# A change to a kernel

A Trainium2 kernel in Tile for eight cores. Each change is traced through the code before it is run; then its result is given, and at the end why.

## The inputs

From the reference program:

~~~python
D_MODEL = 1024
BATCH = 1
SEQ = 512
DEPTH = 2
N_A = DEPTH // 2
N_B = DEPTH - N_A
N_HEADS = 16
HEAD_DIM = D_MODEL // N_HEADS
CONV_W = 3
D_FF = 2816
Q_BLOCK = 128
EPS = 1e-6
kernel_name = "yoco_shortconv_fox_hybrid"
_drawn_inputs = setup_float32
def setup_float32(seed: int = 0) -> dict:
    key = jax.random.key(0)
    ks = jax.random.split(key, 17)
    f32 = jnp.float32
    out_scale = (2 * DEPTH) ** -0.5
    def nrm(k, shape, scale):
        return jax.random.normal(k, shape, f32) * scale
    def gain(k, shape):
        return 1.0 + 0.02 * jax.random.normal(k, shape, f32)
    x = nrm(ks[0], (BATCH, SEQ, D_MODEL), 1.0)
    attn_norm = gain(ks[1], (DEPTH, D_MODEL))
    ffn_norm = gain(ks[2], (DEPTH, D_MODEL))
    a_w_in = nrm(ks[3], (N_A, D_MODEL, 3 * D_MODEL), D_MODEL ** -0.5)
    a_conv = nrm(ks[4], (N_A, CONV_W, D_MODEL), CONV_W ** -0.5)
    a_w_out = nrm(ks[5], (N_A, D_MODEL, D_MODEL), out_scale * D_MODEL ** -0.5)
    kv_norm = gain(ks[6], (D_MODEL,))
    w_kvf = jnp.concatenate([
        nrm(ks[7], (D_MODEL, 2 * D_MODEL), D_MODEL ** -0.5),
        nrm(ks[8], (D_MODEL, N_HEADS), 0.1 * D_MODEL ** -0.5),
    ], axis=1)
    b_f = jax.random.uniform(ks[9], (N_HEADS,), f32, 1.0, 6.0)
    k_norm = gain(ks[10], (HEAD_DIM,))
    b_w_qg = nrm(ks[11], (N_B, D_MODEL, 2 * D_MODEL), D_MODEL ** -0.5)
    q_norm = gain(ks[12], (N_B, HEAD_DIM))
    b_w_out = nrm(ks[13], (N_B, D_MODEL, D_MODEL), out_scale * D_MODEL ** -0.5)
    ffn_w_up = nrm(ks[14], (DEPTH, D_MODEL, 2 * D_FF), D_MODEL ** -0.5)
    ffn_conv = nrm(ks[15], (DEPTH, CONV_W, D_FF), CONV_W ** -0.5)
    ffn_w_down = nrm(ks[16], (DEPTH, D_FF, D_MODEL), out_scale * D_FF ** -0.5)
    return {"x": x, "attn_norm": attn_norm, "ffn_norm": ffn_norm,
            "a_w_in": a_w_in, "a_conv": a_conv, "a_w_out": a_w_out,
            "kv_norm": kv_norm, "w_kvf": w_kvf, "b_f": b_f, "k_norm": k_norm,
            "b_w_qg": b_w_qg, "q_norm": q_norm, "b_w_out": b_w_out,
            "ffn_w_up": ffn_w_up, "ffn_conv": ffn_conv, "ffn_w_down": ffn_w_down}
def setup_float32(seed=0):
    import zlib
    import numpy as np
    out = dict(_drawn_inputs(seed))
    spreads = {}
    factors = {'attn_norm': 3.323,
     'ffn_norm': 5.113,
     'kv_norm': 25.968,
     'k_norm': 24.21,
     'q_norm': 29.185}
    for name, (base, spread) in spreads.items():
        noise = np.random.default_rng([zlib.crc32(name.encode()), seed]).standard_normal(out[name].shape)
        drawn = base * np.exp(spread * noise) if base else spread * noise
        out[name] = __import__('jax').numpy.asarray(drawn.astype(out[name].dtype))
    for name, factor in factors.items():
        out[name] = (out[name] * factor).astype(out[name].dtype)
    return out
def setup_inputs():
    return {k: jnp.asarray(v).astype(jnp.bfloat16) for k, v in setup_float32(0).items()}
~~~

## The kernel

This version passes the check below.

~~~python
import concourse.bass as bass
from concourse import mybir
F32 = mybir.dt.float32
F16 = mybir.dt.float16
BF16 = mybir.dt.bfloat16
ACT = mybir.ActivationFunctionType
OP = mybir.AluOpType
AX = mybir.AxisListType
P = 128
S = 512
D = 1024
K = 8
C = 2
CS = S // C
NB = S // P
BC = CS // P
DFF = 2816
HF = DFF // 8
JT = [118, 117, 117]
EPS = 1e-6
NEG = -1e30
QR = 66
ALL = ("core_a", "core_b", "hbm")
GROUPS = [list(range(8))]
ORDER = [
    32, 0, 15, 4, 21, 22, 25, 35, 27, 37, 36, 23, 29, 17, 26, 38, 1, 5, 28, 33, 30, 31, 39, 34,
    18, 2, 6, 16, 3, 7, 24, 19, 9, 20, 10, 13, 40, 11, 14, 124, 12, 8, 41, 42, 43, 44, 58, 59,
    60, 46, 61, 45, 62, 64, 262, 47, 63, 48, 50, 65, 66, 49, 67, 51, 52, 56, 54, 263, 68, 55, 264, 70,
    73, 57, 69, 72, 228, 71, 231, 53, 232, 230, 233, 229, 265, 227, 226, 74, 75, 77, 87, 78, 79, 76, 80, 81,
    86, 82, 83, 84, 96, 85, 89, 97, 90, 88, 91, 98, 92, 99, 93, 94, 95, 100, 102, 104, 101, 103, 105, 106,
    107, 108, 109, 112, 111, 110, 115, 132, 127, 118, 128, 113, 129, 146, 114, 119, 130, 133, 120, 131, 121, 125, 122, 123,
    134, 147, 126, 148, 135, 149, 136, 156, 137, 166, 138, 167, 150, 181, 139, 158, 151, 159, 168, 172, 140, 152, 160, 141,
    142, 144, 153, 143, 161, 169, 171, 145, 240, 170, 238, 235, 162, 237, 241, 239, 157, 154, 173, 155, 183, 116, 174, 117,
    221, 163, 184, 182, 175, 164, 191, 176, 165, 219, 177, 185, 212, 223, 192, 178, 186, 215, 213, 193, 187, 179, 194, 242,
    188, 222, 198, 208, 204, 195, 180, 205, 189, 243, 214, 196, 217, 190, 207, 236, 224, 197, 225, 244, 220, 216, 218, 234,
    209, 199, 201, 252, 200, 245, 247, 246, 206, 253, 248, 203, 210, 202, 249, 254, 211, 250, 251, 267, 268, 269, 271, 270,
    257, 255, 258, 272, 266, 256, 259, 295, 285, 260, 273, 275, 261, 274, 284, 278, 276, 277, 354, 293, 279, 355, 283, 280,
    357, 294, 287, 353, 296, 298, 356, 288, 308, 286, 307, 289, 281, 301, 282, 316, 297, 358, 302, 317, 299, 303, 300, 306,
    290, 373, 359, 371, 310, 304, 382, 291, 292, 305, 360, 311, 362, 312, 361, 309, 363, 370, 369, 398, 380, 364, 381, 365,
    366, 313, 383, 395, 319, 374, 314, 385, 318, 322, 396, 367, 375, 388, 368, 323, 376, 315, 384, 389, 329, 372, 386, 390,
    405, 336, 320, 387, 377, 406, 330, 394, 321, 339, 399, 379, 391, 378, 335, 393, 324, 327, 340, 400, 397, 326, 392, 328,
    401, 346, 325, 337, 407, 402, 347, 338, 409, 331, 404, 408, 403, 341, 410, 344, 332, 343, 412, 333, 345, 342, 428, 334,
    413, 418, 348, 430, 411, 419, 429, 415, 349, 420, 431, 417, 414, 433, 350, 416, 432, 351, 421, 434, 352, 439, 436, 441,
    440, 438, 435, 442, 422, 437, 450, 423, 443, 425, 444, 426, 424, 427, 447, 451, 448, 449, 446, 452, 445, 454, 456, 453,
    457, 458, 542, 459, 455, 543, 460, 462, 461, 478, 472, 463, 473, 465, 464, 474, 497, 468, 475, 469, 487, 476, 470, 471,
    499, 477, 500, 507, 489, 501, 490, 488, 508, 502, 509, 491, 503, 479, 498, 492, 480, 493, 510, 481, 522, 494, 511, 504,
    482, 523, 495, 524, 496, 505, 525, 512, 506, 483, 526, 484, 527, 544, 514, 513, 528, 485, 515, 486, 545, 529, 516, 532,
    517, 530, 518, 533, 534, 531, 519, 535, 552, 520, 553, 536, 521, 537, 554, 539, 538, 546, 555, 540, 547, 556, 541, 558,
    564, 557, 548, 559, 549, 565, 550, 560, 566, 561, 466, 562, 567, 467, 568, 551, 563, 569,
]
class Tile_:
    def __init__(self, make, shape, dt, psum=False, tag=None, bufs=0, real=None):
        self.make, self.shape, self.dt, self.psum = make, list(shape), dt, psum
        self.tag, self.bufs, self.real = tag, bufs, real
        self.ops = []
    def get(self):
        if self.real is None:
            self.real = self.make()
        return self.real
    def __getitem__(self, ix):
        return Ref(self, [], None)[ix]
class Ref:
    def __init__(self, tile, chain, box):
        self.tile, self.chain, self.box = tile, chain, box
    def __getitem__(self, ix):
        box = self.box
        if box is None:
            ixs = ix if isinstance(ix, tuple) else (ix,)
            full = all(isinstance(i, slice) and i == slice(None) for i in ixs)
            if not full:
                box = []
                for d, n in enumerate(self.tile.shape):
                    i = ixs[d] if d < len(ixs) else slice(None)
                    if isinstance(i, slice):
                        lo, hi, st = i.indices(n)
                        box.append((lo, hi, st))
                    else:
                        box.append((i, i + 1, 1))
        return Ref(self.tile, self.chain + [("__getitem__", (ix,), {})], box)
    def _add(self, name, *a, **k):
        return Ref(self.tile, self.chain + [(name, a, k)], self.box)
    def rearrange(self, *a, **k):
        return self._add("rearrange", *a, **k)
    def unsqueeze(self, *a):
        return self._add("unsqueeze", *a)
    def to_broadcast(self, *a):
        return self._add("to_broadcast", *a)
    def bitcast(self, *a):
        return self._add("bitcast", *a)
    def real(self):
        o = self.tile.get()
        for name, a, k in self.chain:
            o = getattr(o, name)(*a, **k)
        return o
    def region(self):
        return self.box or [(0, n, 1) for n in self.tile.shape]
    def parts(self):
        lo, hi, st = self.region()[0]
        return len(range(lo, hi, st))
    def cols(self):
        n = 1
        for lo, hi, st in self.region()[1:]:
            n *= len(range(lo, hi, st))
        return n
def _real(v):
    return v.real() if isinstance(v, Ref) else v
def _overlap(a, b):
    for (lo, hi, st), (lo2, hi2, st2) in zip(a, b):
        if hi <= lo2 or hi2 <= lo:
            return False
        if st == st2 and st > 1 and (lo - lo2) % st:
            return False
    return True
class Op_:
    def __init__(self, eng, fn, reads, writes, dur, lat, kind=None, dma=0.0):
        self.eng, self.fn, self.reads, self.writes = eng, fn, reads, writes
        self.dur, self.lat, self.kind, self.dma = dur, lat, kind, dma
        self.deps, self.outs, self.n, self.prio = {}, [], 0, 0.0
        self.tiles = []
        for r in reads + writes:
            if r.tile not in self.tiles:
                self.tiles.append(r.tile)
class Rec:
    def __init__(self):
        self.ops, self.hist, self.tags = [], {}, {}
    def add(self, op, after=()):
        last = self.ops[-1] if self.ops else None
        if (
            op.kind == "mm" and last is not None and last.kind == "mm"
            and (op.join or last.n_mm < 8 and last.writes[0].tile is op.writes[0].tile and not op.fresh)
        ):
            self._deps(op, last)
            fn0, fn1 = last.fn, op.fn
            last.fn = lambda: (fn0(), fn1())
            last.reads += op.reads
            last.writes += op.writes
            last.dur += op.dur
            last.n_mm += 1
            for t in op.tiles:
                if t not in last.tiles:
                    last.tiles.append(t)
                    if not t.ops and t.tag:
                        self.tags.setdefault(t.tag, []).append(t)
                    t.ops.append(last)
            return last
        self._deps(op, op)
        for a in after:
            op.deps[a] = None
        self.ops.append(op)
        for t in op.tiles:
            if not t.ops and t.tag:
                self.tags.setdefault(t.tag, []).append(t)
            t.ops.append(op)
        return op
    def _deps(self, op, into):
        for ref, wr in [(r, False) for r in op.reads] + [(r, True) for r in op.writes]:
            reg = ref.region()
            for o, box, w in self.hist.get(id(ref.tile), ()):
                if (w or wr) and o is not into and _overlap(reg, box):
                    l = o.lat if w else 0.05
                    into.deps[o] = max(into.deps.get(o, 0.0), l)
        for ref, wr in [(r, False) for r in op.reads] + [(r, True) for r in op.writes]:
            self.hist.setdefault(id(ref.tile), []).append((into, ref.region(), wr))
    def run(self):
        ops = self.ops
        assert sorted(ORDER) == list(range(len(ops)))
        at = {ops[i]: n for n, i in enumerate(ORDER)}
        for o in ops:
            assert all(at[d] < at[o] for d in o.deps)
        for i in ORDER:
            ops[i].fn()
class Eng:
    def __init__(self, rec, name, eng, is32):
        self.rec, self.name, self.eng, self.is32 = rec, name, eng, is32
    def __getattr__(self, meth):
        def call(*a, **k):
            return self._call(meth, a, k)
        return call
    def _call(self, meth, a, k):
        extra_r = k.pop("also_reads", [])
        extra_w = k.pop("also_writes", [])
        after = k.pop("after", ())
        fresh = k.pop("fresh", False)
        run = k.pop("run", 512)
        join = k.pop("join", False)
        a = list(a)
        writes, reads = [], []
        for i, v in enumerate(a):
            if isinstance(v, Ref):
                (writes if i == 0 else reads).append(v)
        for n, v in k.items():
            if isinstance(v, Ref):
                (writes if n in ("out", "accum_out") else reads).append(v)
        if meth == "tensor_tensor_reduce":
            r = a[7]
            reads.remove(r)
            writes.append(r)
        f = getattr(self.eng, meth)
        def fn():
            return f(*[_real(v) for v in a], **{n: _real(v) for n, v in k.items()})
        dur, lat, kind, dma = self._cost(meth, a, k, reads, writes, run)
        op = Op_(self.name, fn, reads + extra_r, writes + extra_w, dur, lat, kind, dma)
        op.n_mm = 1
        op.fresh = fresh
        op.join = join
        return self.rec.add(op, after)
    def _cost(self, meth, a, k, reads, writes, run):
        w = writes[0] if writes else None
        n = max([r.cols() for r in reads + writes], default=1)
        if meth == "dma_start":
            nb = 2 * w.cols() * w.parts() if w is not None else 2 * n * 128
            return 0.45, 1.7, "d", max(0.02, nb / 360e3 * (512.0 / min(run, 512)))
        if self.name == "T":
            c = w.cols() if meth == "transpose" else reads[1].cols()
            f = 4 if reads[0].tile.dt in self.is32 else 1
            return max(c, 56) * f / 1960.0, 0.25, "mm", 0.0
        if self.name == "V":
            s = 0.065 if not any(r.tile.psum for r in reads) else 0.09
            wide = any(r.tile.dt in self.is32 for r in reads + writes)
            ptr = sum(1 for v in a[2:] if isinstance(v, Ref)) * 0.03
            if meth == "memset":
                return 0.03 + n / 4000.0, 0.15, None, 0.0
            if meth in ("tensor_scalar", "tensor_copy"):
                return s + ptr + n / (960.0 * (1 if wide and any(r.tile.psum for r in reads) else 2 if wide else 2 if any(r.tile.psum for r in reads) else 3.7)), 0.16, None, 0.0
            if meth == "tensor_tensor" and not wide:
                return s + n / 1920.0, 0.16, None, 0.0
            return s + ptr + n / 960.0, 0.16, None, 0.0
        if self.name == "A":
            if meth.startswith("preload"):
                return 1.3, 0.05, "p", 0.0
            return 0.1 + n * 0.00083 + 0.09 * sum(isinstance(k.get(x), Ref) for x in ("scale", "bias")), 0.18, None, 0.0
        if self.name == "G":
            if meth == "memset":
                return 0.05 + n / 2000.0, 0.15, None, 0.0
            if meth == "tensor_tensor":
                return 0.36 + 0.16 * n if n <= 8 else 0.3 + n / 700.0, 0.2, None, 0.0
            return 0.25 + n / 400.0, 0.2, None, 0.0
        return 0.1, 0.1, None, 0.0
def input_shard_spec():
    return {
        "ffn_norm": (None, ALL),
        "a_conv": (None, None, ALL),
        "a_w_out": (None, None, ALL),
        "b_f": (ALL,),
        "b_w_out": (None, None, ALL),
        "ffn_conv": (None, None, ALL),
        "ffn_w_down": (None, None, ALL),
    }
def kernel(tc, ins, outs):
    nc = tc.nc
    with (
        tc.sbuf_pool(name="const", bufs=1) as cp,
        tc.sbuf_pool(name="work", bufs=2) as wp,
        tc.psum_pool(name="psum", bufs=1) as pp,
        nc.allow_non_contiguous_dma(reason="small per-channel vectors"),
    ):
        bufs, slots = {}, {}
        def xbuf(name, slot, shape, dt):
            if slot not in slots:
                slots[slot] = Tile_(None, shape, dt, real=cp.tile(shape, dt, name=slot, tag=slot))
            bufs[name] = slots[slot]
        for c in range(C):
            for n, slot in {"xn": "g1", "bu": "g0", "x1": "g1", "x2": "g2", "o": "g0", "x3": "g1"}.items():
                xbuf("%s_%d" % (n, c), "%s_%d" % (slot, c), [P, K, CS], F16)
            for n in ("s1", "s2", "s3"):
                xbuf("%s_%d" % (n, c), "%s_%d" % (n, c), [P, K, BC], F32)
            for l in range(2):
                for j in range(3):
                    xbuf("h%d_%d_%d" % (l, c, j), "h_%d_%d" % (c, j), [P, K, CS], F16)
        for t in range(NB):
            c, b = divmod(t, BC)
            flat = slots["g2_%d" % c].real[:].rearrange("p k s -> p (k s)")[:, b * D:(b + 1) * D]
            bufs["y_%d" % t] = Tile_(None, [P, K, P], BF16, real=flat.rearrange("p (k s) -> p k s", k=K).bitcast(BF16))
        names = list(bufs)
        with tc.collective(replica_groups=GROUPS, shared_outs=[s_.real[:] for s_ in slots.values()], sems=len(names)) as cc:
            sem = dict(zip(names, cc.sems))
            with tc.manual_schedule():
                rec = Rec()
                body(tc, nc, ins, outs, cp, wp, pp, cc, bufs, sem, rec)
                rec.run()
def body(tc, nc, ins, outs, cp, wp, pp, cc, bufs, sem, rec):
    V, A, G, T, Y = (
        Eng(rec, n, e, {F32}) for n, e in zip("VAGTY", (nc.vector, nc.scalar, nc.gpsimd, nc.tensor, nc.sync))
    )
    out = outs[0]
    tbl = Tile_(None, [1, 1], F32)
    def ct(shape, dt, name):
        return Tile_(None, shape, dt, real=cp.tile(shape, dt, name=name, tag=name))
    def wt(shape, dt, tag, bufs=2):
        return Tile_(lambda: wp.tile(shape, dt, name=tag, tag=tag, bufs=bufs), shape, dt, tag=tag, bufs=bufs)
    def pt_(shape, dt, tag, bufs):
        return Tile_(lambda: pp.tile(shape, dt, name=tag, tag=tag, bufs=bufs), shape, dt, psum=True, tag=tag, bufs=bufs)
    def mm():
        return pt_([P, 512], F32, "mm", 3)
    def mst():
        return pt_([P, 512], F32, "st", 2)
    def tp(dt=F16):
        return pt_([P, 1024 if dt != F32 else 512], dt, "tp", 2)
    sm = Tile_(None, [P, 512], F32, psum=True, real=pp.tile([P, 512], F32, name="sm", tag="sm", bufs=1))
    x = ins["x"][0]
    TS = CS // K
    pa = nc.scalar.partition_id()
    xr = ct([C * TS, D], BF16, "xr")
    xd = ()
    for c in range(C):
        xd = [A.dma_start(out=xr[c * TS:(c + 1) * TS, :], in_=x[bass.ds(pa * TS + c * CS, TS), :], after=xd)]
    g_bc = ct([C * TS, D], BF16, "g_bc")
    xd = A.dma_start(out=g_bc[:], in_=ins["attn_norm"][0:1, :].to_broadcast([C * TS, D]), after=xd)
    A.preload_act_table(ACT.Silu, also_writes=[tbl[:]], after=[xd])
    vr = ct([16, P], BF16, "vr")
    pid = nc.sync.partition_id()
    yd = ()
    wi = ct([P, K, 3 * P], BF16, "wi")
    for i in (1, 2, 0):
        yd = [Y.dma_start(
            out=wi[:, :, i * P:(i + 1) * P],
            in_=ins["a_w_in"][0, :, bass.ds(pid * P + i * D, P)].rearrange("(k p) c -> p k c", p=P),
            run=256,
            after=yd,
        )]
    yd = [Y.dma_start(out=vr[0:3, :], in_=ins["a_conv"][0], after=yd)]
    an_r = ct([8, P], BF16, "an_r")
    Y.dma_start(out=an_r[:], in_=ins["attn_norm"][1].rearrange("(k p) -> k p", p=P), after=yd)
    x_own = ct([P, NB, P], BF16, "x_own")
    w_out = ct([P, K, P], BF16, "w_out")
    Y.dma_start(out=vr[3:5, :], in_=ins["ffn_norm"][:], after=yd)
    Y.dma_start(out=vr[5:13, :], in_=ins["kv_norm"].rearrange("(k p) -> k p", p=P), after=yd)
    fc_r = ct([6, HF], BF16, "fc_r")
    Y.dma_start(out=fc_r[:], in_=ins["ffn_conv"].rearrange("l w h -> (l w) h"), after=yd)
    qk_r = ct([2, 64], BF16, "qk_r")
    w_up = [ct([P, K, 2, HF], BF16, "w_up%d" % l) for l in range(2)]
    w_dn = [ct([118, K, 3, P], BF16, "w_dn%d" % l) for l in range(2)]
    wb = ct([P, K, 514], F16, "wb")
    wb_raw = wb[:].bitcast(BF16)
    wb_out = ct([P, K, P], BF16, "wb_out")
    bf_bc = ct([P, 2], BF16, "bf_bc")
    def load_up(l, i, after=()):
        Y.dma_start(
            after=after,
            out=w_up[l][:, :, i, :],
            in_=ins["ffn_w_up"][l, :, bass.ds(pid * HF + i * DFF, HF)].rearrange("(k p) c -> p k c", p=P),
        )
    def load_dn(l):
        src = ins["ffn_w_down"][l].rearrange("(r h) c -> r (h c)", r=K)
        Y.dma_start(
            out=w_dn[l][0:117, :, :, :].rearrange("p r j c -> p r (j c)"),
            in_=src[:, 0:117 * 3 * P].rearrange("r (p f) -> p r f", f=3 * P),
        )
        Y.dma_start(after=yd if l == 0 else (), out=w_dn[l][117:118, :, 0, :], in_=src[:, 351 * P:352 * P].rearrange("r (o c) -> o r c", o=1))
    qg = ins["b_w_qg"][0]
    kv = ins["w_kvf"]
    WBP = ((0, qg, 0, P), (P, kv, 0, P), (2 * P, kv, D, P), (3 * P, qg, D, P), (4 * P, kv, 2 * D, 2))
    def load_wb(i):
        o, src, base, n = WBP[i]
        Y.dma_start(out=wb_raw[:, :, o:o + n], in_=src[:, bass.ds(pid * n + base, n)].rearrange("(k p) c -> p k c", p=P), run=2 * n)
    def load_small():
        Y.dma_start(out=qk_r[0:1, :], in_=ins["q_norm"][0:1, :], after=yd)
        Y.dma_start(out=qk_r[1:2, :], in_=ins["k_norm"][:].unsqueeze(0), after=yd)
        Y.dma_start(out=bf_bc[:], in_=ins["b_f"][:].unsqueeze(0).to_broadcast([P, 2]), after=yd)
    load_small()
    def later_up(l, i):
        return (lambda: w_up[l][0:1, 0, i, 0:1], lambda: load_up(l, i))
    def later_dn(l):
        return (lambda: w_dn[l][:, 0, 0, 0:1], lambda: load_dn(l))
    def later_wb(i, more=lambda: None):
        o = WBP[i][0]
        return (lambda: wb_raw[0:1, 0, o:o + 1], lambda: (load_wb(i), more()))
    later_wo = (
        lambda: wb_out[0:1, 0, 0:1],
        lambda: Y.dma_start(out=wb_out[:], in_=ins["b_w_out"][0].rearrange("(k p) c -> p k c", p=P), run=256),
    )
    first = (
        (lambda: w_out[0:1, 0, 0:1],
         lambda: Y.dma_start(out=w_out[:], in_=ins["a_w_out"][0].rearrange("(k p) c -> p k c", p=P), run=256)),
        (lambda: x_own[0:1, 0, 0:1],
         lambda: Y.dma_start(out=x_own[:], in_=x[:, bass.ds(pid * P, P)].rearrange("(t p) c -> p t c", p=P), run=256)),
        later_up(0, 0),
    )
    prefetch = {
        "xn_1": first, "bu_0": [later_up(0, 1)], "s1_0": [later_dn(0)],
        "s1_1": [later_wb(1, lambda: load_wb(4)), later_wb(0)], "h0_0_0": [later_wb(2), later_wb(3)],
        "q_0": [later_wo], "q_1": [later_up(1, 0)], "q_2": [later_up(1, 1)], "q_3": [later_dn(1)],
    }
    def fetch(name, op):
        for g, load in prefetch.get(name, ()):
            G.memset(g(), 0.0, after=[op])
            load()
    def gather(name, src, parts=P):
        d = bufs[name]
        def fn():
            dr = d[:].real()
            inc = cc.remote_dma_broadcast_einops(dr[0:parts], src.real(), remote_sem=sem[name], repeat="R p f -> S p R f")
            cc.wait_inc(sem[name], inc, acquire=[dr])
        wide = 2 if src.tile.dt == F32 else 1
        op = Op_("G", fn, [src], [d[:]], 0.05, 0.45, "x", max(0.02, src.parts() * src.cols() * 16 * wide / 360e3))
        fetch(name, rec.add(op))
    id32 = ct([P, P], F32, "id32")
    G.memset(id32[:], 1.0)
    G.affine_select(out=id32[:], in_=id32[:], pattern=[[-1, P]], compare_op=OP.is_equal, fill=0.0, base=0, channel_multiplier=1)
    warm = ct([P, 512], BF16, "warm")
    V.memset(warm[:], 0.0)
    mhalf = ct([P, 4], F32, "mhalf")
    V.memset(mhalf[:], -0.5)
    idb = ct([P, P], BF16, "idb")
    V.tensor_copy(idb[:], id32[:])
    id16 = ct([P, P], F16, "id16")
    V.tensor_copy(id16[:], id32[:])
    ones32 = ct([P, P], F32, "ones32")
    V.memset(ones32[:], 1.0)
    onesb = ct([P, 1], BF16, "onesb")
    V.memset(onesb[:], 1.0)
    tri = ct([P, P], F32, "tri")
    G.memset(tri[:], 1.0)
    G.affine_select(out=tri[:], in_=tri[:], pattern=[[1, P]], compare_op=OP.is_ge, fill=0.0, base=0, channel_multiplier=-1)
    mask = ct([P, P], BF16, "mask")
    G.memset(mask[:], 0.0)
    G.affine_select(out=mask[:], in_=mask[:], pattern=[[-1, P]], compare_op=OP.is_ge, fill=NEG, base=0, channel_multiplier=1)
    ch = ct([P, 2 + S], F16, "ch")
    V.memset(ch[:, 0:2], 0.0)
    a_sb = [[ct([P, 2 + S], F16, "a%d_%d" % (l, j)) for j in range(3)] for l in range(2)]
    for l in range(2):
        for j in range(3):
            V.memset(a_sb[l][j][:, 0:2], 0.0)
    nat = [ct([P, 4, QR], F16, "nat%d" % t) for t in range(NB)]
    for t in range(NB):
        V.memset(nat[t][:, 0:2, 64:66], 16.0)
    gcol = ct([QR, 1], F32, "gcol")
    V.memset(gcol[64:66, :], 1.0)
    def warm_at(op):
        w = mm()
        T.matmul(w[:], warm[:, 0:P], warm[:], start=True, stop=True, after=[op])
    def warm_pe(n):
        w = mst()
        for _ in range(n):
            T.matmul(w[:], warm[:, 0:P], warm[:], start=True, stop=True)
    warm_pe(12)
    NT = C * TS
    junk = wt([NT, D], BF16, "junk", 1)
    ss = ct([NT, 1], F32, "ss")
    A.activation(junk[:], xr[:], ACT.Square, accum_out=ss[:])
    t1x = ct([NT, 1], F32, "t1x")
    V.tensor_scalar(t1x[:], ss[:], 1.0 / D, EPS, OP.mult, OP.add)
    rx = ct([NT, 1], F32, "rx")
    rop = G.tensor_tensor(rx[:], t1x[:], mhalf[0:NT, 0:1], OP.pow)
    xgn = ct([NT, D], F16, "xgn")
    V.tensor_tensor(xgn[:], xr[:], g_bc[:], OP.mult)
    xn = ct([NT, D], F16, "xn")
    pt = tp(F16)
    for z in range(2):
        V.tensor_scalar(xn[:, z * 512:(z + 1) * 512], xgn[:, z * 512:(z + 1) * 512], rx[:], None, OP.mult)
    for k in range(K):
        T.transpose(pt[:, k * NT:(k + 1) * NT], xn[:, k * P:(k + 1) * P], id16[0:NT, 0:NT])
    for c in range(C):
        xs = ct([P, CS], F16, "xs%d" % c)
        src = pt[:, 0:K * NT].rearrange("p (k c s) -> p k c s", k=K, c=C)[:, :, c, :]
        dst = xs[:].rearrange("p (k s) -> p k s", k=K)
        (A.copy if c else V.tensor_copy)(dst, src)
        gather("xn_%d" % c, xs[:])
    for _ in range(10):
        warm_at(rop)
    def conv_(dst, src, w, lo, n, parts):
        t0 = wt([P, CS], F16, "cv0")
        A.activation(t0[0:parts, 0:n], src[0:parts, lo:lo + n], ACT.Identity, scale=w[0])
        t1 = wt([P, CS], F32, "cv1")
        V.scalar_tensor_tensor(t1[0:parts, 0:n], src[0:parts, lo + 1:lo + 1 + n], w[1], t0[0:parts, 0:n], OP.mult, OP.add)
        V.scalar_tensor_tensor(dst, src[0:parts, lo + 2:lo + 2 + n], w[2], t1[0:parts, 0:n], OP.mult, OP.add)
    def in_mm(c, i):
        p_ = mm()
        for k in range(K):
            T.matmul(
                p_[:, 0:CS].rearrange("p (r s) -> p r s", r=8), wi[:, k, i * P:(i + 1) * P],
                bufs["xn_%d" % c][:, :, k * TS:(k + 1) * TS], start=k == 0, stop=k == K - 1,
            )
        return p_
    vrf = ct([P, 13], F32, "vrf")
    anf = ct([P, 8], F32, "anf")
    fcf = ct([P, 3, 6], F32, "fcf")
    xres = ct([P, S], F32, "xres")
    resg = ct([P, S], F32, "resg")
    def vectors():
        pt = tp(BF16)
        T.transpose(pt[:, 0:13], vr[0:13, :], idb[0:13, 0:13])
        T.transpose(pt[:, 48:56], an_r[:], idb[0:8, 0:8])
        for j in range(3):
            T.transpose(pt[0:JT[j], 16 + 8 * j:22 + 8 * j], fc_r[:, j::3], idb[0:6, 0:6])
        V.tensor_copy(vrf[:], pt[:, 0:13])
        for j in range(3):
            V.tensor_copy(fcf[0:JT[j], j, :], pt[0:JT[j], 16 + 8 * j:22 + 8 * j])
        V.tensor_copy(anf[:], pt[:, 48:56])
    vectors()
    for c in range(C):
        pc = in_mm(c, 1)
        ph = in_mm(c, 2)
        pb = in_mm(c, 0)
        c_sb = wt([P, CS], F32, "c_sb")
        A.copy(c_sb[:], pc[:, 0:CS])
        V.tensor_tensor(ch[:, 2 + c * CS:2 + (c + 1) * CS], ph[:, 0:CS], c_sb[:], OP.mult)
        u = wt([P, CS], F32, "u")
        conv_(u[:], ch, [vrf[:, i:i + 1] for i in range(3)], c * CS, CS, P)
        bu = wt([P, CS], F16, "bu")
        V.tensor_tensor(bu[:], pb[:, 0:CS], u[:], OP.mult)
        gather("bu_%d" % c, bu[:])
    pt = tp(BF16)
    for t in range(NB):
        T.transpose(pt[:, t * P:(t + 1) * P], x_own[:, t, :], idb[:])
    A.copy(xres[:], pt[:, 0:S])
    A.activation(resg[:], pt[:, 0:S], ACT.Identity, scale=vrf[:, 3:4])
    def out_mm(c, w, name):
        p_ = sm[:, 256:512]
        for k in range(K):
            T.matmul(p_, w[:, k, :], bufs[name][:, k, :], start=k == 0, stop=k == K - 1, fresh=k == 0)
        return p_
    def send_x(c, p_, name, res, resg_, g, dst):
        cs = slice(c * CS, (c + 1) * CS)
        p_ = p_ if isinstance(p_, Ref) else p_[:, 0:CS]
        xg = wt([P, CS], F16, "xg")
        if g is None:
            xop = V.tensor_tensor(xg[:], p_, res[:, cs], OP.add)
        else:
            xop = V.scalar_tensor_tensor(xg[:], p_, g, resg_[:, cs], OP.mult, OP.add)
        gather(name, xg[:])
        V.tensor_tensor(dst[:, cs], p_, res[:, cs], OP.add)
        if name[:2] != "x2":
            for _ in range(3 if name == "x3_0" else 2):
                warm_at(xop)
        sq = wt([P, CS], BF16, "sq")
        A.activation(sq[:], dst[:, cs], ACT.Square)
        return sq
    nsend = []
    def send_s(sq, sname):
        o = 32 + 2 * len(nsend)
        nsend.append(sname)
        for b in range(BC):
            T.matmul(sm[:, o + b:o + b + 1], sq[:, b * P:(b + 1) * P], onesb[:], start=True, stop=True)
        sc = wt([P, BC], F32, "sc")
        V.tensor_copy(sc[:], sm[:, o:o + BC])
        gather(sname, sc[:])
    def norm_cols(sname, dt=F32):
        st = wt([P, BC], F32, "st")
        V.tensor_reduce(st[:], bufs[sname][:].rearrange("p r b -> p b r"), AX.X, OP.add)
        t1 = wt([P, BC], F32, "t1")
        V.tensor_scalar(t1[:], st[:], 1.0 / D, EPS, OP.mult, OP.add)
        r = wt([P, BC], dt, "r16" if dt == F16 else "r")
        G.tensor_tensor(r[:], t1[:], mhalf[:, 0:BC], OP.pow)
        return t1, r
    def norm_rows(sname):
        _, r = norm_cols(sname, F16)
        p_ = tp(F32)
        for b in range(BC):
            T.matmul(p_[:, b * P:(b + 1) * P], r[:, b:b + 1].to_broadcast([P, P]), id16[:], start=True, stop=True)
        rb = wt([P, CS], F32, "rb")
        A.copy(rb[:], p_[:, 0:CS])
        return rb
    def up_mm(l, c, j, i, xname, p_):
        n = JT[j]
        src = bufs["%s_%d" % (xname, c)]
        o = i * CS
        for k in range(K):
            T.matmul(p_[0:n, o:o + CS], w_up[l][:, k, i, j::3], src[:, k, :], start=k == 0, stop=k == K - 1, fresh=k == 0)
    def up_a(l, c, j, pa, rb):
        n = JT[j]
        V.tensor_tensor(a_sb[l][j][0:n, 2 + c * CS:2 + (c + 1) * CS], pa[0:n, 0:CS], rb[0:n, :], OP.mult)
        u = wt([P, CS], F32, "u")
        conv_(u[0:n, :], a_sb[l][j], [fcf[0:n, j, 3 * l + i:3 * l + i + 1] for i in range(3)], c * CS, CS, n)
        s_ = wt([P, CS], F32, "silu")
        A.activation(s_[0:n, :], u[0:n, :], ACT.Silu, also_reads=[tbl[:]])
        return s_
    def up_g(l, c, j, pg, rb, s_):
        n = JT[j]
        gr = wt([P, CS], F32, "gr")
        h = wt([P, CS], F16, "h", 4)
        if j < 2:
            G.tensor_tensor(gr[0:n, :], s_[0:n, :], rb[0:n, :], OP.mult)
            V.tensor_tensor(h[0:n, :], pg[0:n, CS:2 * CS], gr[0:n, :], OP.mult)
        else:
            V.tensor_tensor(gr[0:n, :], pg[0:n, CS:2 * CS], rb[0:n, :], OP.mult)
            V.tensor_tensor(h[0:n, :], gr[0:n, :], s_[0:n, :], OP.mult)
        gather("h%d_%d_%d" % (l, c, j), h[0:n, :], n)
    def ffn_up(l, c, xname, sname):
        rb = norm_rows("%s_%d" % (sname, c))
        for j in range(3):
            p_ = (mm, mst)[(3 * c + j) % 5 > 2]()
            up_mm(l, c, j, 0, xname, p_)
            up_mm(l, c, j, 1, xname, p_)
            s_ = up_a(l, c, j, p_, rb)
            up_g(l, c, j, p_, rb, s_)
    x1 = ct([P, S], F32, "x1f")
    x2 = ct([P, S], F32, "x2f")
    x3 = ct([P, S], F32, "x3f")
    for c in range(C):
        p_ = out_mm(c, w_out, "bu_%d" % c)
        send_s(send_x(c, p_, "x1_%d" % c, xres, resg, vrf[:, 3:4], x1), "s1_%d" % c)
    for c in range(C):
        ffn_up(0, c, "x1", "s1")
    def down_mm(c):
        p_ = mm()
        for j in range(3):
            n = JT[j]
            for k in range(K):
                T.matmul(p_[:, 0:CS], w_dn[0][0:n, k, j, :], bufs["h0_%d_%d" % (c, j)][0:n, k, :], start=j == 0 and k == 0, stop=j == 2 and k == K - 1, fresh=k == 0)
        return p_
    bff = ct([P, 2], F32, "bff")
    def fold_wb(i, eng):
        o, _, _, n = WBP[i]
        for k in range(K):
            gs = anf[:, k:k + 1] if i in (0, 3) else vrf[:, 5 + k:6 + k]
            if eng is A:
                A.activation(wb[:, k, o:o + n], wb_raw[:, k, o:o + n], ACT.Identity, scale=gs)
            else:
                eng.tensor_scalar(wb[:, k, o:o + n], wb_raw[:, k, o:o + n], gs, None, OP.mult)
    A.preload_act_table_set("natural_log_exp_and_others", also_writes=[tbl[:]])
    fold_wb(3, A)
    fold_wb(2, A)
    fold_wb(0, V)
    fold_wb(4, V)
    fold_wb(1, V)
    for c in range(C):
        p_ = down_mm(c)
        send_s(send_x(c, p_, "x2_%d" % c, x1, None, None, x2), "s2_%d" % c)
    V.tensor_copy(bff[:], bf_bc[:])
    pt = tp(BF16)
    T.transpose(pt[0:64, 0:2], qk_r[:], idb[0:2, 0:2])
    qn = wt([64, 2], F32, "qn")
    V.tensor_copy(qn[:], pt[0:64, 0:2])
    V.scalar_tensor_tensor(gcol[0:64, :], qn[:, 0:1], 0.125, qn[:, 1:2], OP.mult, OP.mult)
    A.activation(resg[:], x2[:], ACT.Identity, scale=vrf[:, 4:5])
    v_sb = ct([P, NB, P], F16, "v_sb")
    sig = ct([P, NB, P], F32, "sig")
    ls = ct([P, NB, 2], F32, "ls")
    TH = ct([QR, 4, S], F16, "TH")
    def qkv_mm(t):
        c, b = divmod(t, BC)
        src = bufs["x2_%d" % c]
        bs = slice(b * P, (b + 1) * P)
        pq = mm()
        pf = sm[:, 2 * t:2 * t + 2]
        for k in range(K):
            T.matmul(pf, src[:, k, bs], wb[:, k, 512:514], start=k == 0, stop=k == K - 1, fresh=k == 0)
        for k in range(K):
            T.matmul(pq[:], src[:, k, bs], wb[:, k, 0:512], start=k == 0, stop=k == K - 1, join=True)
        return pq, pf
    def cols_for(c):
        t1, r = norm_cols("s2_%d" % c)
        et = wt([P, BC], F32, "et")
        V.tensor_scalar(et[:], t1[:], EPS, None, OP.mult)
        nr = wt([P, BC], F32, "nr")
        V.tensor_scalar(nr[:], r[:], -1.0, None, OP.mult)
        return r, et, nr
    def qe1(t, pq, pf, cols):
        b = t % BC
        r, et, nr = (z[:, b:b + 1] for z in cols)
        f = wt([P, 2], F32, "f")
        V.scalar_tensor_tensor(f[:], pf, r, bff[:], OP.mult, OP.add)
        fa = wt([P, 2], F32, "fa")
        V.scalar_tensor_tensor(fa[:], f[:], -1.0, f[:], OP.mult, OP.min)
        sq = wt([P, 256], F32, "sqk")
        A.activation(sq[:], pq[:, 0:256], ACT.Square)
        A.activation(fa[:], fa[:], ACT.Exp, also_reads=[tbl[:]])
        A.activation(fa[:], fa[:], ACT.Ln, bias=1.0, also_reads=[tbl[:]])
        s4 = wt([P, 4], F32, "s4")
        V.tensor_reduce(s4[:], sq[:].rearrange("p (h d) -> p h d", h=4), AX.X, OP.add)
        d4 = wt([P, 4], F32, "d4")
        V.tensor_scalar(d4[:], s4[:], 1.0 / 64, et, OP.mult, OP.add)
        rq = wt([P, 4], F32, "rq")
        fetch("q_%d" % t, G.tensor_tensor(rq[:], d4[:], mhalf[:], OP.pow))
        V.scalar_tensor_tensor(ls[:, t, :], f[:], 0.0, fa[:], OP.min, OP.subtract)
        e = wt([P, P], F32, "e", 4)
        A.activation(e[:], pq[:, 384:512], ACT.Exp, scale=nr, also_reads=[tbl[:]])
        A.activation(v_sb[:, t, :], pq[:, 256:384], ACT.Identity, scale=r)
        return rq, e
    def qnat(t, pq, rq):
        V.tensor_tensor(
            nat[t][:, :, 0:64], pq[:, 0:256].rearrange("p (h d) -> p h d", h=4), rq[:].unsqueeze(2).to_broadcast([P, 4, 64]), OP.mult
        )
    def gate_sig(t, e):
        A.activation(e[:], e[:], ACT.Ln, bias=1.0, also_reads=[tbl[:]])
        A.activation(sig[:, t, :], e[:], ACT.Exp, scale=-1.0, also_reads=[tbl[:]])
    lsum = ct([P, NB, 2], F32, "lsum")
    def cum(t):
        pcu = sm[:, 16 + 2 * t:18 + 2 * t]
        before = ls[:, 0, :]
        if t > 1:
            before = lsum[:, t, :]
            V.tensor_tensor(before, ls[:, t - 1, :], ls[:, 0, :] if t == 2 else lsum[:, t - 1, :], OP.add)
        T.matmul(pcu, tri[:], ls[:, t, :], start=True, stop=t == 0, fresh=True)
        if t:
            T.matmul(pcu, ones32[:], before, start=False, stop=True)
        V.tensor_scalar(nat[t][:, 2:4, 64], pcu, -1.0 / 16, None, OP.mult)
        V.scalar_tensor_tensor(nat[t][:, 2:4, 65], pcu, -1.0 / 16, nat[t][:, 2:4, 64], OP.mult, OP.subtract)
    def qk_tr(t):
        pt = tp(F16)
        for i in range(4):
            T.transpose(pt[0:QR, i * P:(i + 1) * P], nat[t][:, i, :], id16[:])
        V.tensor_copy(TH[:, 0:2, t * P:(t + 1) * P], pt[0:QR, 0:256].rearrange("p (i s) -> p i s", i=2))
        A.activation(TH[:, 2:4, t * P:(t + 1) * P], pt[0:QR, 256:512].rearrange("p (i s) -> p i s", i=2), ACT.Identity, scale=gcol[:, 0:1])
    oT = [ct([P, CS], F16, "oT%d" % c) for c in range(C)]
    def s_mm(i, h):
        W = (i + 1) * P
        ps = mst()
        T.matmul(ps[:, 0:W], TH[:, h, i * P:(i + 1) * P], TH[:, 2 + h, 0:W], start=True, stop=False)
        T.matmul(ps[:, W - P:W], idb[:], mask[:], start=False, stop=True)
        return ps
    def s_exp(i, h, ps, l_):
        W = (i + 1) * P
        nm = wt([P, 1], F32, "nm", 4)
        V.tensor_reduce(nm[:], ps[:, 0:W], AX.X, OP.max, negate=True)
        pr = wt([P, S], F16, "pr", 4)
        op = A.activation(pr[:, 0:W], ps[:, 0:W], ACT.Exp, bias=nm[:], accum_out=l_[:, h:h + 1], also_reads=[tbl[:]])
        if i > 1:
            warm_at(op)
        return pr
    def p_tr(i, h, pr):
        W = (i + 1) * P
        pt = tp(F16)
        for kb in range(i + 1):
            T.transpose(pt[:, kb * P:(kb + 1) * P], pr[:, kb * P:(kb + 1) * P], id16[:])
        pts = wt([P, S], F16, "pts", 4)
        if h:
            V.tensor_copy(pts[:, 0:W], pt[:, 0:W])
        else:
            A.copy(pts[:, 0:W], pt[:, 0:W])
        return pts
    def attn_s(i):
        l_ = wt([P, 2], F32, "l_", 4)
        ps = [s_mm(i, h) for h in range(2)]
        return [s_exp(i, h, ps[h], l_) for h in range(2)], l_
    def attn_pv(i, st):
        prs, l_ = st
        rl = wt([P, 2], F32, "rl", 4)
        V.reciprocal(rl[:], l_[:])
        sl = wt([P, P], F32, "sl", 4)
        for h in range(2):
            hs = slice(h * 64, (h + 1) * 64)
            G.tensor_scalar(sl[:, hs], sig[:, i, hs], rl[:, h:h + 1], None, OP.mult)
        po = sm[:, 64 + 192 * (i % 2):192 + 192 * (i % 2)]
        pts = [p_tr(i, h, prs[h]) for h in range(2)]
        for h in range(2):
            for kb in range(i + 1):
                T.matmul(po[:, h * 64:(h + 1) * 64], pts[h][:, kb * P:(kb + 1) * P], v_sb[:, kb, h * 64:(h + 1) * 64], start=kb == 0, stop=kb == i)
        og = wt([P, P], F16, "og")
        op = V.tensor_tensor(og[:], po, sl[:], OP.mult)
        if i > 1:
            warm_at(op)
            warm_at(op)
        return og
    def o_tr(i, og):
        c, b = divmod(i, BC)
        pt = tp(F16)
        T.transpose(pt[:, 0:P], og[:], id16[:])
        V.tensor_copy(oT[c][:, b * P:(b + 1) * P], pt[:, 0:P])
    for c in range(C):
        for t in (2 * c, 2 * c + 1):
            pq, pf = qkv_mm(t)
            if t % BC == 0:
                cols = cols_for(c)
            rq, e = qe1(t, pq, pf, cols)
            qnat(t, pq, rq)
            cum(t)
            qk_tr(t)
            gate_sig(t, e)
        for i in (2 * c, 2 * c + 1):
            o_tr(i, attn_pv(i, attn_s(i)))
        gather("o_%d" % c, oT[c][:])
    A.preload_act_table(ACT.Silu, also_writes=[tbl[:]])
    for c in range(C):
        p_ = out_mm(c, wb_out, "o_%d" % c)
        send_s(send_x(c, p_, "x3_%d" % c, x2, resg, vrf[:, 4:5], x3), "s3_%d" % c)
    for c in range(C):
        ffn_up(1, c, "x3", "s3")
    x3T = ct([P, NB, P], F32, "x3T")
    for c in range(C):
        pt = tp(F32)
        for b in range(BC):
            T.matmul(pt[:, b * P:(b + 1) * P], x3[:, c * CS + b * P:c * CS + (b + 1) * P], id32[:], start=True, stop=True)
        A.copy(x3T[:, c * BC:(c + 1) * BC, :], pt[:, 0:CS].rearrange("p (b s) -> p b s", b=BC))
    for t in range(NB):
        c, b = divmod(t, BC)
        bs = slice(b * P, (b + 1) * P)
        p_ = mm()
        for j in range(3):
            n = JT[j]
            for k in range(K):
                T.matmul(p_[:, 0:P], bufs["h1_%d_%d" % (c, j)][0:n, k, bs], w_dn[1][0:n, k, j, :], start=j == 0 and k == 0, stop=j == 2 and k == K - 1, fresh=k == 0)
        y = wt([P, P], BF16, "y", 4)
        V.tensor_tensor(y[:], p_[:, 0:P], x3T[:, t, :], OP.add)
        gather("y_%d" % t, y[:])
        Y.dma_start(out=out[0, t * P:(t + 1) * P, :].rearrange("p (r c) -> p r c", r=K), in_=bufs["y_%d" % t][:])
~~~

## The check

Each version is built for the chip and then run in the instruction-level simulator with its race detector on. The run must end, and the outputs must be finite and agree with the reference within bounds. A version can fail by a data race, a semaphore race, a deadlock, NaN or inf, wrong values, a read of memory that it has not written, or a refusal by the build. The simulator fills memory that was never written with NaN and refuses most reads of bytes that still belong to an earlier tile. Tile gives a tile its slot at its first write; tiles of one tag take their slots in the order in which the code first writes them, while other ready work may be reordered; a deadlock over slots is found when the kernel is built. The race detector takes semaphore waits and drains, with what follows from them, as order. Queue order serves between TensorE's matmuls and transposes, except in the row-tile case below; on another engine it does not order a compute instruction's write after an earlier compute instruction's read, whatever the distance. It also counts as data races, when nothing orders them, two engines on one PSUM bank and 32-partition quadrant, reads included; two matmuls from different row tiles of one tiling mode into one bank and quadrant; and two Pool instructions in which different Q7 cores both read or both write the same 16 partitions, the cores being counted from each operand's start partition. A wait on an engine's compute instruction covers its earlier compute instructions. Most reads of SBUF or PSUM bytes last written under another tensor's name are refused, padding included.

## Change 1, to the kernel above

~~~diff
--- before.py
+++ after.py
@@ -23,30 +23,31 @@
 ALL = ("core_a", "core_b", "hbm")
 GROUPS = [list(range(8))]
 ORDER = [
-    32, 0, 15, 4, 21, 22, 25, 35, 27, 37, 36, 23, 29, 17, 26, 38, 1, 5, 28, 33, 30, 31, 39, 34,
-    18, 2, 6, 16, 3, 7, 24, 19, 9, 20, 10, 13, 40, 11, 14, 124, 12, 8, 41, 42, 43, 44, 58, 59,
-    60, 46, 61, 45, 62, 64, 262, 47, 63, 48, 50, 65, 66, 49, 67, 51, 52, 56, 54, 263, 68, 55, 264, 70,
-    73, 57, 69, 72, 228, 71, 231, 53, 232, 230, 233, 229, 265, 227, 226, 74, 75, 77, 87, 78, 79, 76, 80, 81,
-    86, 82, 83, 84, 96, 85, 89, 97, 90, 88, 91, 98, 92, 99, 93, 94, 95, 100, 102, 104, 101, 103, 105, 106,
-    107, 108, 109, 112, 111, 110, 115, 132, 127, 118, 128, 113, 129, 146, 114, 119, 130, 133, 120, 131, 121, 125, 122, 123,
-    134, 147, 126, 148, 135, 149, 136, 156, 137, 166, 138, 167, 150, 181, 139, 158, 151, 159, 168, 172, 140, 152, 160, 141,
-    142, 144, 153, 143, 161, 169, 171, 145, 240, 170, 238, 235, 162, 237, 241, 239, 157, 154, 173, 155, 183, 116, 174, 117,
-    221, 163, 184, 182, 175, 164, 191, 176, 165, 219, 177, 185, 212, 223, 192, 178, 186, 215, 213, 193, 187, 179, 194, 242,
-    188, 222, 198, 208, 204, 195, 180, 205, 189, 243, 214, 196, 217, 190, 207, 236, 224, 197, 225, 244, 220, 216, 218, 234,
-    209, 199, 201, 252, 200, 245, 247, 246, 206, 253, 248, 203, 210, 202, 249, 254, 211, 250, 251, 267, 268, 269, 271, 270,
-    257, 255, 258, 272, 266, 256, 259, 295, 285, 260, 273, 275, 261, 274, 284, 278, 276, 277, 354, 293, 279, 355, 283, 280,
-    357, 294, 287, 353, 296, 298, 356, 288, 308, 286, 307, 289, 281, 301, 282, 316, 297, 358, 302, 317, 299, 303, 300, 306,
-    290, 373, 359, 371, 310, 304, 382, 291, 292, 305, 360, 311, 362, 312, 361, 309, 363, 370, 369, 398, 380, 364, 381, 365,
-    366, 313, 383, 395, 319, 374, 314, 385, 318, 322, 396, 367, 375, 388, 368, 323, 376, 315, 384, 389, 329, 372, 386, 390,
-    405, 336, 320, 387, 377, 406, 330, 394, 321, 339, 399, 379, 391, 378, 335, 393, 324, 327, 340, 400, 397, 326, 392, 328,
-    401, 346, 325, 337, 407, 402, 347, 338, 409, 331, 404, 408, 403, 341, 410, 344, 332, 343, 412, 333, 345, 342, 428, 334,
-    413, 418, 348, 430, 411, 419, 429, 415, 349, 420, 431, 417, 414, 433, 350, 416, 432, 351, 421, 434, 352, 439, 436, 441,
-    440, 438, 435, 442, 422, 437, 450, 423, 443, 425, 444, 426, 424, 427, 447, 451, 448, 449, 446, 452, 445, 454, 456, 453,
-    457, 458, 542, 459, 455, 543, 460, 462, 461, 478, 472, 463, 473, 465, 464, 474, 497, 468, 475, 469, 487, 476, 470, 471,
-    499, 477, 500, 507, 489, 501, 490, 488, 508, 502, 509, 491, 503, 479, 498, 492, 480, 493, 510, 481, 522, 494, 511, 504,
-    482, 523, 495, 524, 496, 505, 525, 512, 506, 483, 526, 484, 527, 544, 514, 513, 528, 485, 515, 486, 545, 529, 516, 532,
-    517, 530, 518, 533, 534, 531, 519, 535, 552, 520, 553, 536, 521, 537, 554, 539, 538, 546, 555, 540, 547, 556, 541, 558,
-    564, 557, 548, 559, 549, 565, 550, 560, 566, 561, 466, 562, 567, 467, 568, 551, 563, 569,
+    20, 1, 14, 0, 21, 35, 24, 17, 37, 31, 26, 15, 16, 29, 28, 2, 4, 36, 32, 34, 38, 33, 27, 30,
+    22, 3, 5, 19, 23, 18, 6, 25, 141, 9, 8, 10, 7, 13, 40, 39, 11, 41, 42, 12, 44, 43, 69, 45,
+    72, 73, 46, 70, 47, 68, 48, 55, 71, 50, 54, 52, 61, 64, 66, 62, 53, 65, 58, 57, 63, 56, 67, 49,
+    74, 51, 75, 272, 273, 84, 79, 80, 77, 76, 78, 82, 81, 83, 85, 243, 274, 87, 275, 86, 88, 90, 89, 99,
+    91, 96, 97, 100, 98, 102, 95, 103, 101, 105, 104, 112, 115, 106, 113, 111, 114, 107, 118, 93, 110, 116, 109, 122,
+    108, 117, 120, 119, 121, 123, 129, 124, 125, 126, 127, 92, 128, 132, 163, 144, 135, 145, 130, 146, 149, 131, 147, 136,
+    173, 148, 137, 138, 142, 139, 151, 143, 164, 165, 140, 152, 175, 166, 153, 150, 154, 176, 183, 155, 177, 188, 184, 156,
+    178, 167, 179, 185, 174, 157, 168, 158, 159, 161, 160, 169, 186, 198, 162, 242, 187, 170, 180, 190, 189, 181, 191, 171,
+    182, 192, 172, 133, 200, 134, 60, 250, 201, 193, 59, 208, 240, 194, 202, 235, 195, 203, 199, 210, 233, 229, 239, 251,
+    204, 247, 252, 196, 211, 236, 231, 197, 241, 205, 212, 219, 209, 249, 225, 213, 224, 206, 214, 248, 253, 222, 207, 244,
+    246, 220, 238, 237, 223, 215, 221, 94, 245, 218, 254, 216, 217, 262, 227, 255, 232, 257, 228, 256, 263, 258, 230, 234,
+    226, 259, 264, 260, 261, 305, 267, 278, 268, 279, 281, 280, 265, 276, 266, 282, 269, 277, 317, 270, 306, 271, 326, 307,
+    308, 327, 311, 318, 309, 364, 312, 310, 365, 313, 367, 316, 363, 283, 295, 284, 285, 366, 286, 294, 288, 287, 303, 314,
+    289, 315, 368, 293, 304, 290, 319, 383, 392, 369, 371, 291, 370, 380, 296, 292, 372, 390, 374, 373, 391, 375, 381, 379,
+    376, 408, 297, 320, 393, 405, 384, 298, 377, 394, 395, 378, 299, 321, 385, 415, 300, 322, 406, 398, 323, 301, 302, 386,
+    324, 325, 382, 328, 329, 416, 330, 396, 387, 332, 397, 331, 399, 404, 388, 333, 400, 346, 389, 337, 345, 334, 349, 409,
+    338, 339, 347, 401, 335, 350, 403, 410, 340, 336, 348, 411, 402, 407, 356, 418, 357, 354, 417, 351, 422, 355, 412, 353,
+    341, 419, 352, 358, 414, 413, 423, 359, 342, 420, 360, 438, 361, 343, 425, 428, 440, 439, 426, 429, 421, 427, 344, 424,
+    443, 441, 362, 430, 442, 431, 444, 449, 432, 445, 450, 433, 451, 446, 435, 460, 447, 452, 434, 436, 448, 453, 437, 454,
+    457, 461, 458, 459, 455, 462, 456, 464, 466, 463, 465, 468, 552, 467, 553, 469, 472, 470, 471, 487, 475, 482, 478, 483,
+    473, 484, 497, 474, 479, 485, 498, 480, 486, 481, 489, 507, 499, 490, 517, 500, 491, 522, 501, 518, 509, 519, 502, 532,
+    510, 492, 503, 511, 493, 504, 520, 508, 521, 512, 494, 534, 513, 488, 524, 535, 505, 525, 536, 506, 533, 526, 527, 523,
+    495, 528, 514, 496, 529, 515, 543, 537, 516, 530, 538, 542, 531, 549, 539, 556, 540, 544, 554, 541, 545, 557, 555, 546,
+    558, 547, 568, 559, 548, 574, 560, 550, 562, 551, 569, 563, 561, 564, 575, 565, 570, 566, 576, 571, 476, 572, 577, 477,
+    578, 567, 573, 579,
 ]
 class Tile_:
     def __init__(self, make, shape, dt, psum=False, tag=None, bufs=0, real=None):
@@ -299,17 +300,17 @@
     sm = Tile_(None, [P, 512], F32, psum=True, real=pp.tile([P, 512], F32, name="sm", tag="sm", bufs=1))
     x = ins["x"][0]
     TS = CS // K
-    pa = nc.scalar.partition_id()
+    pid = nc.sync.partition_id()
     xr = ct([C * TS, D], BF16, "xr")
-    xd = ()
-    for c in range(C):
-        xd = [A.dma_start(out=xr[c * TS:(c + 1) * TS, :], in_=x[bass.ds(pa * TS + c * CS, TS), :], after=xd)]
+    yd = [Y.dma_start(
+        out=xr[:].rearrange("(c s) d -> c s d", c=C),
+        in_=x.rearrange("(c r s) d -> r c s d", c=C, r=K)[bass.ds(pid, 1)].rearrange("o c s d -> (o c) s d"),
+    )]
     g_bc = ct([C * TS, D], BF16, "g_bc")
-    xd = A.dma_start(out=g_bc[:], in_=ins["attn_norm"][0:1, :].to_broadcast([C * TS, D]), after=xd)
+    xd = A.dma_start(out=g_bc[:], in_=ins["attn_norm"][0:1, :].to_broadcast([C * TS, D]))
+    vr = ct([16, P], BF16, "vr")
+    xd = A.dma_start(out=vr[0:3, :], in_=ins["a_conv"][0], after=[xd])
     A.preload_act_table(ACT.Silu, also_writes=[tbl[:]], after=[xd])
-    vr = ct([16, P], BF16, "vr")
-    pid = nc.sync.partition_id()
-    yd = ()
     wi = ct([P, K, 3 * P], BF16, "wi")
     for i in (1, 2, 0):
         yd = [Y.dma_start(
@@ -318,7 +319,6 @@
             run=256,
             after=yd,
         )]
-    yd = [Y.dma_start(out=vr[0:3, :], in_=ins["a_conv"][0], after=yd)]
     an_r = ct([8, P], BF16, "an_r")
     Y.dma_start(out=an_r[:], in_=ins["attn_norm"][1].rearrange("(k p) -> k p", p=P), after=yd)
     x_own = ct([P, NB, P], BF16, "x_own")
@@ -433,13 +433,16 @@
         w = mst()
         for _ in range(n):
             T.matmul(w[:], warm[:, 0:P], warm[:], start=True, stop=True)
-    warm_pe(12)
+    warm_pe(8)
     NT = C * TS
-    junk = wt([NT, D], BF16, "junk", 1)
-    ss = ct([NT, 1], F32, "ss")
-    A.activation(junk[:], xr[:], ACT.Square, accum_out=ss[:])
+    H = 640
+    junk = ct([NT, D], F32, "junk")
+    ss = ct([NT, 3], F32, "ss")
+    A.activation(junk[:, 0:H], xr[:, 0:H], ACT.Square, accum_out=ss[:, 0:1])
+    V.scalar_tensor_tensor(junk[:, H:D], xr[:, H:D], 1.0 / D, xr[:, H:D], OP.mult, OP.mult, accum_out=ss[:, 1:2])
+    V.tensor_scalar(ss[:, 2:3], ss[:, 1:2], EPS, None, OP.add)
     t1x = ct([NT, 1], F32, "t1x")
-    V.tensor_scalar(t1x[:], ss[:], 1.0 / D, EPS, OP.mult, OP.add)
+    V.scalar_tensor_tensor(t1x[:], ss[:, 0:1], 1.0 / D, ss[:, 2:3], OP.mult, OP.add)
     rx = ct([NT, 1], F32, "rx")
     rop = G.tensor_tensor(rx[:], t1x[:], mhalf[0:NT, 0:1], OP.pow)
     xgn = ct([NT, D], F16, "xgn")
@@ -454,9 +457,11 @@
         xs = ct([P, CS], F16, "xs%d" % c)
         src = pt[:, 0:K * NT].rearrange("p (k c s) -> p k c s", k=K, c=C)[:, :, c, :]
         dst = xs[:].rearrange("p (k s) -> p k s", k=K)
-        (A.copy if c else V.tensor_copy)(dst, src)
+        xop = (A.copy if c else V.tensor_copy)(dst, src)
+        for _ in range(5):
+            warm_at(xop)
         gather("xn_%d" % c, xs[:])
-    for _ in range(10):
+    for _ in range(7):
         warm_at(rop)
     def conv_(dst, src, w, lo, n, parts):
         t0 = wt([P, CS], F16, "cv0")
@@ -488,6 +493,9 @@
             V.tensor_copy(fcf[0:JT[j], j, :], pt[0:JT[j], 16 + 8 * j:22 + 8 * j])
         V.tensor_copy(anf[:], pt[:, 48:56])
     vectors()
+    dg = ct([P, 3, P], BF16, "dg")
+    for i in range(3):
+        V.tensor_scalar(dg[:, i, :], idb[:], vrf[:, i:i + 1], None, OP.mult)
     for c in range(C):
         pc = in_mm(c, 1)
         ph = in_mm(c, 2)
@@ -495,10 +503,15 @@
         c_sb = wt([P, CS], F32, "c_sb")
         A.copy(c_sb[:], pc[:, 0:CS])
         V.tensor_tensor(ch[:, 2 + c * CS:2 + (c + 1) * CS], ph[:, 0:CS], c_sb[:], OP.mult)
-        u = wt([P, CS], F32, "u")
-        conv_(u[:], ch, [vrf[:, i:i + 1] for i in range(3)], c * CS, CS, P)
+        b_sb = wt([P, CS], F32, "b_sb")
+        A.copy(b_sb[:], pb[:, 0:CS])
+        pu = mst()
+        for i in range(3):
+            T.matmul(pu[:, 0:CS], dg[:, i, :], ch[:, i + c * CS:i + c * CS + CS], start=i == 0, stop=i == 2, fresh=i == 0)
         bu = wt([P, CS], F16, "bu")
-        V.tensor_tensor(bu[:], pb[:, 0:CS], u[:], OP.mult)
+        xop = V.tensor_tensor(bu[:], pu[:, 0:CS], b_sb[:], OP.mult)
+        for _ in range(4):
+            warm_at(xop)
         gather("bu_%d" % c, bu[:])
     pt = tp(BF16)
     for t in range(NB):
@@ -521,7 +534,7 @@
         gather(name, xg[:])
         V.tensor_tensor(dst[:, cs], p_, res[:, cs], OP.add)
         if name[:2] != "x2":
-            for _ in range(3 if name == "x3_0" else 2):
+            for _ in range(3 if name in ("x3_0", "x1_0") else 2):
                 warm_at(xop)
         sq = wt([P, CS], BF16, "sq")
         A.activation(sq[:], dst[:, cs], ACT.Square)
@@ -602,6 +615,11 @@
     bff = ct([P, 2], F32, "bff")
     def fold_wb(i, eng):
         o, _, _, n = WBP[i]
+        if n == 2:
+            eng.tensor_tensor(
+                wb[:, :, o:o + n], wb_raw[:, :, o:o + n], vrf[:, 5:13].unsqueeze(2).to_broadcast([P, K, n]), OP.mult
+            )
+            return
         for k in range(K):
             gs = anf[:, k:k + 1] if i in (0, 3) else vrf[:, 5 + k:6 + k]
             if eng is A:
~~~

### Trace

1. The diff, in order.
- `ORDER` is replaced: 570 entries become 580.
- The loads change. `pa` and two A-queue loads of `xr` become one Y-queue load through three-dimensional views. `vr` is created earlier and `a_conv` moves to the A queue.
- `warm_pe(12)` becomes 8 (tag `st`).
- The sum of squares is split: `junk` is now a const tile [64,1024] F32 and `ss` is [64,3]. One ScalarE and one VectorE accumulation are combined by two further V ops.
- Warm matmuls move and grow in number (tag `mm`).
- `dg` [128,3,128] BF16 is new.
- The first convolution becomes three matmuls into `pu = mst()`, and `b_sb` is new.
- `x1_0` gets one more warm matmul.
- `fold_wb(4)` becomes a single broadcast `tensor_tensor`.

2. Does the number of ops match `assert sorted(ORDER) == list(range(len(ops)))`?
- The x load gives -1. The a_conv load only moves.
- `warm_pe` merges up to eight matmuls on one tile, so 12 made two ops and 8 make one: -1.
- Two V ops are added for the sum: +2.
- Each `warm_at` has its own tile and does not merge: +10 and -3.
- `dg` adds 3.
- Each c drops three conv ops, gains a copy and one merged pu op, and adds 4 warms: +3, twice, so +6.
- `x1_0` adds 1, and the fold gives 8 to 1, so -7.
- The sum is -1-1+2+7+3+6+1-7 = 10, and 570+10 = 580. The count agrees.

3. Do the dependencies hold in the new order? Numbering gives xr load 0, g_bc 1, a_conv 2, preload 3, wi 4-6, V and G constants 14-37, warm_pe 38, squares 39 and 40, sums 41 and 42, pow 43, xgn 44, xn 45-46, transposes 47, copies 48 and 55, gathers 54 and 61, vectors 75-80, dg 81-83, first loop 84-98, second loop 99-111.
- The list has `40, 39, 11, 41, 42, 12, 44, 43, 69, 45, 72, 73, 46, 70, 47, 68, 48, 55`: sources come before users.
- `141` stands early. Counting on from 115 (the first `out_mm`), it is `load_wb(4)`, the unguarded load inside `later_wb(1, ...)`; it reads nothing on chip and is the only writer of its columns before the fold.
- A wrong order elsewhere would trip `assert all(at[d] < at[o] ...)`, but this stretch holds.

4. Can the `mm` slots (three) deadlock? Warm tiles have no reader, so each frees after its write. The crowded stretch is `84, 79, 80, 77, 76, 78, 82, 81, 83, 85, 243, 274, 87, 275, 86, 88, 90, 89, 99, 91, 96, 97, 100, 98, 102, 95, 103, 101, 105, 104`.
- 84, 85 and 86 hold three slots. 87 reads 84, 88 reads 85 and 89 reads 86, all ahead of 99.
- 100 and the warm 95 take the other two. 101 follows 102, the reader of 99.
- 104 reads 101 before the next warm.
At no point does a new tile need a slot whose reader comes later.

5. Tags `st` and `tp` in the same stretch.
- `st`: 38 is junk without a reader. 90 is read by 91, and 105 by 106, both soon after. Two slots suffice.
- `tp`: 47 is read by 48 and 55 before 75. 273, the `qk_r` transpose, takes the other slot and is read at 274. 75 is read by 76-80. 112 comes later, when both are free. No cycle shows.

6. The x source. `x.rearrange("(c r s) d -> r c s d", c=C, r=K)` has c=2, r=8, s=32. Row = 256c + 32r + s, which with r = pid equals the old `pa * TS + c * CS + s`. The merge "(o c)" joins a dim of count 1, so its step never matters to the address; the view is [2,32,1024]. A builder that demands nested steps even for a count of 1 could object, but no line shows it.

7. The x destination: `xr[:].rearrange("(c s) d -> c s d", c=C)`. The leading dim steps 32 partitions and the second steps one. The Trainium skill, on DMA engines, warns that an SBUF-side pattern whose non-leading dim steps whole partitions builds and runs but is mis-addressed. Does this pattern reach the queue in that form? Here c and s are exactly nested: 32 times the step of s is the step of c, so the view is the whole tile in its natural order and collapses to [64 partitions, 1024]. If the two dims are joined before issue, the write is the plain one. If not, partitions other than 0 and 32 stay unwritten and op 39 reads them. The printed code does not show whether the lowering joins them. This remains open and is the largest risk.

8. The sum of squares. Op 39 writes `ss[:, 0:1]` from columns 0-639, unscaled. Op 40 computes (x/1024)*x over 640-1023 with its sum in `ss[:, 1:2]`. Then `ss[:, 2:3]` = that + EPS, and t1x = ss0/1024 + ss2. This is the old mean plus EPS, provided the accumulator output adds. `Eng._call` lists `accum_out` as a write, so 41 depends on 40 and 42 on 39. The two junk halves are disjoint bytes. Both V inputs are `xr`, starting in quadrant 0.

9. The convolution by matmul. `dg[:, i, :]` is the identity scaled per partition by `vrf[:, i]`. `a_conv` is BF16, so the diagonal is exact. The product gives w_i[m]·ch[m, n+i].
- For c=0, i=0 reads columns 0-255 and i=2 reads 2-257. For c=1, i=0 reads 256-511 and i=2 reads 258-513.
- Columns 0-1 are zeroed by op 26; the rest are written by 88 and 103, and 103 (columns 258-513) does not touch what 90 reads.
- The first matmul has `start` and the last `stop`, in a bank of their own; the accumulation is fp32.
- BF16 weights against F16 moving data are two 16-bit operands; `wi` against `xn` has the same mix.
- `bu` reads `pu` from PSUM and `b_sb` from SBUF, so only one VectorE input is in PSUM, as the Trainium skill's PSUM page requires.

10. `vr` is written by ops 2, 8 and 9 on two queues, at rows 0-2, 3-4 and 5-12. The transpose 75 reads rows 0-12 and depends on all three; all are ahead of it in `ORDER`. Rows 13-15 stay unread.

11. The folded write: `wb_raw[:, :, 512:514]` times `vrf[:, 5:13]` broadcast over n=2. Column 5+k is the kv gain of block k, the scalar used before. Output and input are the same bytes, both 2-byte types, element on element. Both SBUF inputs start at partition 0.

12. Cross-core reuse: `x1_0` lands in g1_0 over `xn_0`. A peer sends it only after receiving this core's `bu_0`. `bu_0` needs 88 and 89, hence 84-86, the last readers of `xn_0`. The new path through `pu` and `b_sb` keeps that chain. Semaphores stay one per gather.

13. Space: `junk` goes from 2 KiB to 4 KiB; `dg` adds 768 bytes and `b_sb` 2 KiB. Const and shared tiles come to roughly 145 KiB and the work pool to about 36 KiB, well under 208 KiB.

14. Weighing: count, order, slots, arithmetic and cross-core reuse all close. The riskiest new access is the load of `xr`; its two partition dims nest exactly and cover the tile in order, which makes an ordinary 64-partition write the likelier reading. If it is not joined, the failure would be NaN or unwritten rows at the first square. The forecast is a pass, with that doubt kept.

Verdict before the run: it passes the check (chance of passing: 66 in 100).

### Result

The version read memory that it had not written, or went out of bounds.

~~~text
concourse.bass_interp.WorkerFailure: Worker process crashed during simulation: 1 (exit code 1), 2 (exit code 1), 3 (exit code 1), 4 (exit code 1), 5 (exit code 1), 6 (exit code 1), 7 (exit code 1), 8 (exit code 1)
Worker 1 raised ValueError: xr_129: access pattern [[32768, 2], [1, 32768]] at element offset 0, with 2-byte elements, spans bytes [0, 65536) of each partition, counted from the tensor's first byte there, but the tensor's bytes there are [0, 2048). On trn2 a run past the end does not wrap into the next partition: it lands on whatever is allocated after the tensor in the same one. Keep the access inside the tensor, or allocate one tensor that covers the whole range
(The other workers' errors are in this exception's `raised`, and on stderr.)
~~~

## Trying a fix

Step 7 found it: in xr_129's pattern `[[32768, 2], [1, 32768]]` the partition dim is c, and s with d became one run of 65536 bytes against a row of 2048. Each half needs dim 0 over its 32 partitions; two copies inside one recorded op keep `ORDER` at 580.

~~~diff
--- before.py
+++ after.py
@@ -303,8 +303,11 @@
     pid = nc.sync.partition_id()
     xr = ct([C * TS, D], BF16, "xr")
-    yd = [Y.dma_start(
-        out=xr[:].rearrange("(c s) d -> c s d", c=C),
-        in_=x.rearrange("(c r s) d -> r c s d", c=C, r=K)[bass.ds(pid, 1)].rearrange("o c s d -> (o c) s d"),
-    )]
+    def load_x():
+        for c in range(C):
+            nc.sync.dma_start(
+                out=xr[c * TS:(c + 1) * TS, :].real(),
+                in_=x[bass.ds(pid * TS + c * CS, TS), :],
+            )
+    yd = [rec.add(Op_("Y", load_x, [], [xr[:]], 0.9, 1.7, "d", 0.36))]
     g_bc = ct([C * TS, D], BF16, "g_bc")
     xd = A.dma_start(out=g_bc[:], in_=ins["attn_norm"][0:1, :].to_broadcast([C * TS, D]))
~~~

Each copy now has a plain 32-partition destination and the same rows as the kernel that passed, with `pid` read on the issuing queue. The op still declares all of `xr` as written and stays number 0, so the order assertion holds. What the crash may have hidden remains: the `accum_out` of `scalar_tensor_tensor` and the matmul convolution. These keep the forecast well short of certain. Chance of passing: 74 in 100.

The patched version passed the check.

The run confirms that two plain 32-partition loads cure the fault, with no order added, and that the rest of the change passes with them; the patched version was not run on a chip. It gives up the single transfer for `xr`, though both loads stay on the Y queue under one recorded op. The costs 0.9 and 0.36 given to `Op_` are unused by the fixed `ORDER`.

## Why change 1 failed

The Trainium skill's DMA page decides the case: the partition comes from dim 0 alone, and later steps run on inside that partition's row. Before the change each load took a row slice of `xr`, whose dim 0 was the partitions. A chip would not make the folded load right either: the page reports such patterns building and running on trn2, with data landing in unrelated SBUF bytes.

The trace in hindsight. Step 7 quoted the right line and the right warning, but it left the case open and did not find the fault, as the try says it did: it argued that c and s "are exactly nested" and that the view "collapses to [64 partitions, 1024]". Nesting in flat order does not help: the view leads with c, so dim 0 counts 2 entries in place of 64. The line `out=xr[:].rearrange("(c s) d -> c s d", c=C)` and the rule were enough to decide.

The failure it imagined, unwritten rows at the first square, did not come about: the access itself was refused as out of bounds.

Step 2's count of 580 holds, and the patched version passes with it. The forecast of a pass in step 14 rested on "the likelier reading", which no line supports.

To carry over. When a change folds several DMAs into one by rearranging the SBUF side, check that dim 0 of the resulting pattern still counts every partition and that the remaining dims fit in one partition's row; exact nesting in flat order does not make a partition split legal.
